# A change to a kernel

A Trainium2 kernel in Tile. Each change is traced through the code before it is run; then its result is given, and at the end why.

## The inputs

From the reference program:

~~~python
D_MODEL = 1024
BATCH = 1
SEQ = 1024
DEPTH = 1
GRID_W = 64
CTX_LEN = 256
FOURIER_WIDTH = D_MODEL // 2
FOURIER_GROUPS = 4
FOURIER_GROUP_DIM = FOURIER_WIDTH // FOURIER_GROUPS
LRU_WIDTH = D_MODEL
LRU_HEADS = 8
LRU_HEAD_DIM = LRU_WIDTH // LRU_HEADS
LRU_CONV_W = 4
LRU_C = 8.0
N_DIR = 2
D_FF = 2816
N_MOD = 6
RMS_EPS = 1e-6
IN_WIDTH = FOURIER_WIDTH + 2 * LRU_WIDTH + 2 * D_MODEL
kernel_name = "fourier_rglru_convffn_hybrid_dit"
_drawn_inputs = setup_inputs
def setup_inputs(seed: int = 0) -> dict:
    key = jax.random.key(seed)
    ks = jax.random.split(key, 24)
    f32 = jnp.float32
    L, D, R, F = DEPTH, D_MODEL, LRU_WIDTH, FOURIER_WIDTH
    def nrm(k, shape, scale):
        return jax.random.normal(k, shape, f32) * scale
    a_target = jax.random.uniform(ks[12], (L, N_DIR, R), f32, 0.9, 0.999)
    sig = a_target ** (1.0 / LRU_C)
    lru_lambda = jnp.log(sig) - jnp.log1p(-sig)
    return {
        "x": nrm(ks[0], (BATCH, SEQ, D), 1.0),
        "c": nrm(ks[1], (BATCH, D), 1.0),
        "ctx": nrm(ks[2], (BATCH, CTX_LEN, D), 1.0),
        "c_ctx": nrm(ks[3], (D,), 1.0),
        "mod_w": nrm(ks[4], (L, D, N_MOD * D), 0.5 * D ** -0.5),
        "mod_b": nrm(ks[5], (L, N_MOD * D), 0.02),
        "norm1_g": 1.0 + nrm(ks[6], (L, D), 0.02),
        "norm2_g": 1.0 + nrm(ks[7], (L, D), 0.02),
        "w_in": nrm(ks[8], (L, D, IN_WIDTH), D ** -0.5),
        "lru_conv_w": nrm(ks[9], (L, LRU_CONV_W, R), LRU_CONV_W ** -0.5),
        "lru_conv_b": nrm(ks[10], (L, R), 0.02),
        "lru_ga_w": nrm(ks[11], (L, N_DIR, LRU_HEADS, LRU_HEAD_DIM, LRU_HEAD_DIM), LRU_HEAD_DIM ** -0.5),
        "lru_ga_b": nrm(ks[13], (L, N_DIR, R), 0.02),
        "lru_gx_w": nrm(ks[14], (L, N_DIR, LRU_HEADS, LRU_HEAD_DIM, LRU_HEAD_DIM), LRU_HEAD_DIM ** -0.5),
        "lru_gx_b": nrm(ks[15], (L, N_DIR, R), 0.02),
        "lru_lambda": lru_lambda,
        "w_fourier": nrm(ks[16], (L, F, D), F ** -0.5),
        "w_lru_out": nrm(ks[17], (L, R, D), R ** -0.5),
        "w_o": nrm(ks[18], (L, D, D), D ** -0.5),
        "ffn_w_up": nrm(ks[19], (L, D, 2 * D_FF), D ** -0.5),
        "ffn_conv_w": nrm(ks[20], (L, 3, 3, 2 * D_FF), 1.0 / 3.0),
        "ffn_conv_b": nrm(ks[21], (L, 2 * D_FF), 0.02),
        "ffn_w_down": nrm(ks[22], (L, D_FF, D), D_FF ** -0.5),
        "final_g": 1.0 + nrm(ks[23], (D,), 0.02),
    }
def setup_inputs(seed=0):
    import zlib
    import numpy as np
    out = dict(_drawn_inputs(seed))
    spreads = {}
    factors = {'ctx': 2.944,
     'norm1_g': 6.526,
     'norm2_g': 8.0,
     'lru_ga_b': 8.0,
     'lru_gx_b': 8.0,
     'ffn_conv_b': 8.0,
     'final_g': 2.915}
    for name, (base, spread) in spreads.items():
        noise = np.random.default_rng([zlib.crc32(name.encode()), seed]).standard_normal(out[name].shape)
        drawn = base * np.exp(spread * noise) if base else spread * noise
        out[name] = __import__('jax').numpy.asarray(drawn.astype(out[name].dtype))
    for name, factor in factors.items():
        out[name] = (out[name] * factor).astype(out[name].dtype)
    return out
~~~

## The kernel

This version passes the check below. Parts that the changes do not touch are left out, as marked.

~~~python
import math
from collections import deque
import numpy as np
import concourse.bass as bass
from concourse import mybir
F32 = mybir.dt.float32
F32R = mybir.dt.float32r
AF = mybir.ActivationFunctionType
OP = mybir.AluOpType
S, D, C = 1024, 1024, 256
KT = D // 128
GH, GW = 16, 64
FF = 2816
NP = FF // 128
# ... lines 15 to 18 left out
    return bass.AP(tensor=ap.tensor, offset=ap.offset + step * (n - 1), ap=[ap.ap[0], [-step, n]])
class Slots:
# ... lines 21 to 29 left out
    def narrow(self):
        assert len(self.f5) == N5
        self.wide.release()
        self.wide = self.tc.alloc_tile_pool(name="narrow", bufs=1, reuse_waits="tile")
# ... lines 34 to 37 left out
    def room_all(self):
        return len(self.f4) + len(self.f5)
# ... lines 40 to 45 left out
    def get(self, shape, dt=F32, big=False, any_=False):
        if big or any_ and self.other(math.prod(shape[1:])):
            tag = self.f5.popleft()
        else:
            tag = self.f4.popleft()
        self.n += 1
        t = (self.pool if tag[0] == "a" else self.wide).tile(list(shape), dt, name=f"s{self.n}", tag=tag)
        self.tag[id(t)] = (tag, t)
        return t
    def free(self, *ts):
        for t in ts:
            tag, _ = self.tag.pop(id(t))
            (self.f4 if tag[0] == "a" else self.f5).append(tag)
            self.n += 1
            self.since[tag] = self.n
class Weight:
    def __init__(self, k, load, shape, scale=None, hi="act", lo="dve"):
        self.k, self._load, self.shape, self.scale = k, load, shape, scale
# ... lines 64 to 71 left out
    def split(self):
        k = self.k
        self.hi = k.sl.get(self.shape, F32R, any_=k.any_)
        self.lo = k.sl.get(self.shape, F32R, any_=k.any_)
        k.copy(self.hi_eng, self.hi, self.raw)
        k.sub(self.lo_eng, self.lo, self.raw, self.hi.bitcast(F32))
        k.sl.free(self.raw)
        self.raw = None
# ... lines 80 to 82 left out
class K:
    def __init__(self, tc, pools, a):
        self.tc, self.nc = tc, tc.nc
        self.cp, self.sp, self.gp, self.dp = pools
        self.pp = tc.alloc_tile_pool(name="psum", bufs=1, space=bass.MemoryType.PSUM)
        self.a = a
        self.sl = Slots(tc, self.sp)
        self.any_ = False
        self.U = {}
# ... lines 92 to 95 left out
    def copy(self, eng, out, in_):
        if eng == "act":
            self.nc.scalar.activation(out, in_, AF.Copy)
        elif eng == "dve":
            self.nc.vector.tensor_copy(out, in_)
        else:
            self.nc.gpsimd.tensor_scalar(out, in_, 1.0, None, op0=OP.mult)
    def sub(self, eng, out, a, b):
        (self.nc.vector if eng == "dve" else self.nc.gpsimd).tensor_tensor(out, a, b, op=OP.subtract)
    def big(self):
        return self.pp.tile([128, 1024], F32, name="big", tag="big", bufs=3)
    def sm(self):
        return self.pp.tile([128, 512], F32, name="sm", tag="sm", bufs=2)
# ... lines 109 to 141 left out
    def mm3(self, outs, hi, lo, rhi, rlo, ks, fresh=True, ends=True):
# ... lines 143 to 152 left out
    def setup(self):
# ... lines 154 to 184 left out
        for bi, b in enumerate(blocks):
# ... lines 186 to 192 left out
            elif bi == 2:
                self.rest = self.cp.tile([128, 512], F32, name="rest")
                at = n
# ... lines 196 to 207 left out
    def par_load(self, i, eng, part=None):
# ... lines 209 to 215 left out
        ps = self.sm()
# ... lines 217 to 220 left out
        ps = self.sm()
        o = 0
        for t, n, _ in self.blocks[2:]:
# ... lines 224 to 248 left out
        nc.scalar.activation(e, e, AF.Exp, scale=-1.0)
# ... lines 250 to 263 left out
    def mod_row(self, q):
        row = self.sl.get([128, 1024], any_=True)
        src = self.a["mod_b"][0:1, q * 1024:(q + 1) * 1024]
        self.nc.sync.dma_start(row, bass.AP(tensor=src.tensor, offset=src.offset, ap=[[0, 128], [1, 1024]]))
        return row
    def mod(self, depth=3):
        nc, sl = self.nc, self.sl
# ... lines 271 to 314 left out
        ps = self.sm()
# ... lines 316 to 345 left out
        ps = self.sm()
# ... lines 347 to 349 left out
    def mod_sums(self, q, acc, h):
# ... lines 351 to 354 left out
        ps = self.sm()
# ... lines 356 to 358 left out
        nc.vector.tensor_reduce(t[:, 4 * h:4 * h + 4], ps.rearrange("p (i n) -> p i n", i=4),
                                axis=mybir.AxisListType.X, op=OP.add)
        if h:
            nc.vector.tensor_tensor(t, t, self.par["modb"][:, 8 * q:8 * q + 8], op=OP.add)
            if q == 3:
                self.sh2 = t
            else:
                self.a2 = self.cp.tile([128, 8], F32, name="a2")
                nc.vector.scalar_tensor_tensor(self.a2, t, 1.0, self.par["n2g"], op0=OP.add, op1=OP.mult)
    def rstd(self, ss):
        nc = self.nc
        v = nc.vector
        n = ss.shape[-1]
        self.nr = getattr(self, "nr", 0) + 1
        r = self.cp.tile([128, n], F32, name=f"r{self.nr}")
        t = self.cp.tile([128, n], F32, name=f"t{self.nr}")
        nc.scalar.activation(t, ss, AF.Sqrt, bias=self.eps, scale=1.0 / D)
# ... lines 376 to 381 stand in the diff
            v.tensor_tensor(r, r, t, op=OP.mult)
            return r
        return rest
    def start(self):
        nc, a, sl = self.nc, self.a, self.sl
        self.any_ = True
# ... lines 388 to 401 left out
        ss = self.cp.tile([128, 10], F32, name="ss1")
        def squares(ts, t0):
            for i, x in enumerate(ts):
                junk = sl.get([128, 1024], any_=True)
                nc.scalar.activation(junk, x, AF.Square, accum_out=ss[:, t0 + i:t0 + i + 1])
                sl.free(junk)
        def scaled(ts, t0, r=None):
# ... lines 409 to 446 left out
        def norm(k, al, be):
            hi, lo = sl.get([128, S], F32R), sl.get([128, S], F32R)
            f = sl.get([128, S], any_=True)
            nc.scalar.activation(hi, xT[k], AF.Identity, bias=be, scale=al)
            nc.vector.tensor_scalar(f, xT[k], al, be, op0=OP.mult, op1=OP.add)
            self.sub("dve", lo, f, hi.bitcast(F32))
            sl.free(xT[k], f)
            self.hh.append(hi)
            self.hl.append(lo)
# ... lines 456 to 461 left out
        def units(k, which=(0, 1)):
            last = []
# ... lines 464 to 525 left out
        self.any_ = False
# ... lines 527 to 537 left out
        ps = self.big()
# ... lines 539 to 551 left out
    def w_gate(self, j):
        nc, a = self.nc, self.a
        kk = self
        class G:
            small = True
            def load(s):
                s.raw = kk.gp.tile([128, 4, 128], F32, name="graw", tag="graw")
                nc.sync.dma_start(s.raw[:, 0:2, :], a["lru_ga_w"][0, :, j].rearrange("d p f -> p d f"))
                nc.sync.dma_start(s.raw[:, 2:4, :], a["lru_gx_w"][0, :, j].rearrange("d p f -> p d f"))
            def split(s):
                s.hi = kk.gp.tile([128, 4, 128], F32R, name="ghi", tag="ghi")
                s.lo = kk.gp.tile([128, 4, 128], F32R, name="glo", tag="glo")
                kk.copy("dve", s.hi, s.raw)
                kk.sub("dve", s.lo, s.raw, s.hi.bitcast(F32))
# ... lines 566 to 570 left out
    def w_rows(self, ap, k, scale, lo="pool"):
        nc = self.nc
        w = Weight(self, lambda t: nc.sync.dma_start(t, ap[k * 128:(k + 1) * 128, :]), [128, 1024],
                   scale=scale, hi="act", lo=lo)
# ... lines 575 to 582 left out
        q.append(self.w_cols(win, GR, hi="act", lo="pool"))
        q.append(self.w_cols(win, LX, hi="dve", lo="pool"))
# ... lines 585 to 599 left out
    def proj(self, w, ps, chunks=(0, 1), ks=range(KT)):
# ... lines 601 to 605 left out
        nc, sl = self.nc, self.sl
# ... lines 607 to 625 left out
        nc.scalar.activation(u, z, AF.Identity, bias=self.par["cb"][:, j:j + 1], scale=tap[2])
# ... lines 627 to 636 left out
        nc, sl = self.nc, self.sl
# ... lines 638 to 671 left out
        nc, sl = self.nc, self.sl
# ... lines 673 to 680 left out
        U = self.usplit(U) if U is not None else None
# ... lines 682 to 696 left out
        ps = self.big()
# ... lines 698 to 702 left out
        nc, sl = self.nc, self.sl
        self.p = []
        u, ps = self.zx(0)
        self.conv1(0, u[:, C:], ps, S)
        U = self.usplit(u)
# ... lines 708 to 732 left out
        nc, sl = self.nc, self.sl
        self.any_ = True
# ... lines 735 to 763 left out
    def fold(self, k):
        nc, sl = self.nc, self.sl
        H, Q = 512, 256
# ... lines 767 to 788 left out
        self.U[k] = hi, lo
        yield
    def fourier(self):
        nc, sl, a = self.nc, self.sl, self.a
        self.any_ = True
        H, Q = 512, 256
        sl.keep = 6
# ... lines 796 to 856 left out
        self.U = {}
# ... lines 858 to 864 left out
        bank = []
        for _ in range(2):
# ... lines 867 to 869 left out
        V = []
# ... lines 871 to 906 left out
        def both(x):
# ... lines 908 to 914 left out
        for j in range(1, 5):
            k = 2 * j - 2
            project(k, self.U.pop(k))
            at = []
# ... lines 919 to 929 left out
        def position(ps, i, m, lhs, mids=None):
# ... lines 931 to 937 left out
        def pair(t):
# ... lines 939 to 952 left out
            for i, (o, y) in enumerate(zip(outs, (c, c, s, s))):
                def at(x):
                    x = x[0:126, 0:H + (i == 0)]
                    return x[:, 1::2] if i % 2 else x[:, 2::2] if i else x[:, 0::2]
# ... lines 957 to 986 left out
        def weights(c):
# ... lines 988 to 993 left out
            eng, lo_eng = (nc.gpsimd, "pool") if c else (nc.vector, "dve")
# ... lines 995 to 1031 left out
        def fmm(j, od, ea, eb):
# ... lines 1033 to 1035 left out
            A, B = slice(0, Q), slice(Q, H + 2)
# ... lines 1037 to 1073 left out
        for j in range(8):
# ... lines 1075 to 1080 left out
            last, rest = rest, merge(j, ps, pb)
# ... lines 1082 to 1094 left out
    def omm(self, t, ps, ks=range(KT)):
# ... lines 1096 to 1101 left out
    def out_proj(self):
        nc, sl, a = self.nc, self.sl, self.a
# ... lines 1104 to 1109 left out
        def fetch():
            t = len(x)
            if t < 8:
                x[t] = sl.get([128, 1024], any_=True)
                nc.sync.dma_start(x[t], a["x"][0, t * 128:(t + 1) * 128, :])
        fetch()
        sl.keep = 0
        ss = self.cp.tile([128, 8], F32, name="ss2")
        xn = {}
# ... lines 1119 to 1129 left out
        self.B = {}
        f0 = {}
        def form(name):
            self.B[name] = [[sl.get([128, 2, 512], F32R, any_=True) for _ in range(2)] for _ in range(2)]
        def split(name, k, f, eng, hi=None):
            h, l = [self.B[name][i][k // 2][:, k % 2, :] for i in range(2)]
            if hi is None:
                self.copy("act", h, f)
            else:
                hi(h)
            self.sub(eng, l, f, h.bitcast(F32))
        def transposed(ps, c, k):
            for t in range(4):
                nc.tensor.transpose(ps[:, t * 128:(t + 1) * 128], xn[4 * c + t][:, k * 128:(k + 1) * 128], self.ident)
            return self.a2[:, k:k + 1], self.sh2[:, k:k + 1]
        def turn0(k):
            if k == 0:
                form("B11")
            if k == 4:
                form("B21")
            kp = k % 4
            if k < 4:
                f0[kp] = sl.get([128, 2, 512], any_=True)
            ps = self.sm()
            sc, sh = transposed(ps, 0, k)
            f = f0[kp][:, k // 4]
            nc.vector.tensor_scalar(f, ps, sc, sh, op0=OP.mult, op1=OP.add)
            split("B21" if k > 3 else "B11", kp, f, "dve",
# ... lines 1158 to 1196 stand in the diff
                mm = self.omm(t, ps, (6, 7))
            else:
                ps = self.big()
                mm = self.omm(t, ps)
            if t == 7:
                self.up_load(0)
            for i, f in enumerate(mm):
                f()
                if i == (5 if t < 3 else 17) and rest:
                    rest.pop()()
# ... lines 1207 to 1209 left out
                if t == 7 and i % 6 == 5:
                    ws[i // 6].done()
                    if i // 6 < len(early):
                        early[i // 6]()
# ... lines 1214 to 1216 left out
            if t == 7:
                sl.free(self.g1row)
                rest.pop()()
            if t == 3:
                sl.free(*self.mh[0], *self.ml[0])
            fetch()
        self.pp.release()
# ... lines 1224 to 1242 stand in the diff
        for name, b in (("rg", n), ("rv", NP + n)):
            u[name] = sl.get([128, 1024], any_=True)
            self.nc.sync.dma_start(u[name], w[b])
    def up_sums(self, n, which=(0, 1, 2)):
        p, u = self.nc.gpsimd, self.U[n]
        L, R = slice(0, 512), slice(512, 1024)
        rg, rv = u["rg"], u["rv"]
        if 0 in which:
            u["x"] = self.sl.get([128, 1024], any_=True)
            p.tensor_tensor(u["x"][:, L], rg[:, L], rv[:, L], op=OP.subtract)
        if 1 in which:
            p.tensor_tensor(rv[:, L], rv[:, L], rv[:, R], op=OP.add)
        if 2 in which:
            p.tensor_tensor(u["x"][:, R], rv[:, R], u["x"][:, L], op=OP.subtract)
    def up_split(self, n, i):
        sl, u = self.sl, self.U[n]
        L, R = slice(0, 512), slice(512, 1024)
        name = self.PRODUCTS[i][0]
        t, e = {"A11": ("rg", L), "S1": ("rv", L), "S2": ("x", R), "A12": ("rg", R), "S3": ("x", L), "S4": ("rg", R),
                "A22": ("rv", R)}[name]
        src = u[t][:, e]
        w = u["w"][name] = sl.get([128, 2, 512], F32R, any_=True)
        self.copy("act", w[:, 0], src)
# ... lines 1266 to 1275 stand in the diff
    def up_banks(self, n):
        u = self.U[n]
        u["g"], u["v"] = [self.pp.tile([128, 1024], F32, name=x, tag="up", bufs=4) for x in ("ug", "uv")]
    def bank(self, n, b):
        t = self.U[n]["g" if b[0] == "a" else "v"]
        return t[:, 512:] if b[1] == "1" else t[:, 0:512]
    def up_touch(self, n, b):
        x = self.B["B11"][0][0][:, 0, :]
        self.nc.tensor.matmul(self.bank(n, b), x[:, 0:128], x, start=True, stop=True)
    def up_product(self, n, i):
        nc, u = self.nc, self.U[n]
# ... lines 1287 to 1293 stand in the diff
            for m, (x, y) in enumerate(((hi, h), (hi, l), (lo, h))):
                first = fresh and k == 0 and m == 0
                nc.tensor.matmul(o, x, y, start=first, stop=k == 3 and m == 2, skip_group_check=not fresh)
        self.sl.free(w)
# ... lines 1298 to 1317 stand in the diff
        nc.scalar.activation(acc, ps, AF.Identity, bias=self.par["fcb"][:, ti:ti + 1], scale=self.fcw(4, ti))
        a3 = acc.rearrange("p (y x) -> p y x", y=GH)
        p3 = ps.rearrange("p (y x) -> p y x", y=GH)
        taps = deque()
        for dy in (-1, 0, 1):
            for dx in (-1, 0, 1):
                if dy == 0 and dx == 0:
                    continue
# ... lines 1326 to 1328 left out
                taps.append(lambda o=o, i=i, w=self.fcw((dy + 1) * 3 + dx + 1, ti):
                            nc.vector.scalar_tensor_tensor(o, i, w, o, op0=OP.mult, op1=OP.add))
        return acc, taps
    def gelu(self, n):
        g = self.U[n]["ga"]
        self.nc.scalar.activation(g, g, AF.Gelu_apprx_tanh)
    def glu(self, n):
        nc, u = self.nc, self.U[n]
        nc.gpsimd.tensor_tensor(u["ga"], u["ga"], u["va"], op=OP.mult)
        self.sl.free(u["va"])
        nc.sync.dma_start(self.G[n], u["ga"])
        self.sl.free(u["ga"])
        del self.U[n]
    def taps(self, n, x, count):
        t = self.U[n][x]
        for _ in range(min(count, len(t))):
            t.popleft()()
    def ffn(self):
# ... lines 1347 to 1500 stand in the diff
        def pair():
# ... lines 1502 to 1606 stand in the diff
        self.lru()
        self.lru_out()
        self.fourier()
        self.out_proj()
        self.ffn()
def build(tc, a):
    with tc.tile_pool(name="const", bufs=1) as cp, tc.tile_pool(name="slots", bufs=1) as sp, \
            tc.tile_pool(name="gate", bufs=1) as gp, \
            tc.tile_pool(name="scratch", bufs=1, space=bass.MemoryType.DRAM) as dp, tc.manual_schedule():
        k = K(tc, (cp, sp, gp, dp), a)
        k.run()
        k.pp.release()
        k.sl.wide.release()
_INS = ['x', 'c', 'ctx', 'c_ctx', 'mod_b', 'norm1_g', 'norm2_g', 'lru_conv_w', 'lru_conv_b',
        'lru_ga_w', 'lru_ga_b', 'lru_gx_w', 'lru_gx_b', 'lru_lambda', 'w_o',
        'ffn_conv_w', 'ffn_conv_b', 'ffn_w_down', 'final_g']
_OUT = ((1, 1024, 1024), 'float32')
def _tables():
    m = np.arange(128)
    ang = 2 * np.pi * np.outer(m, m) / 128
    sc = 1.0 / math.sqrt(1024 * 128)
    chan = list(range(1, 64)) + [0, 64]
    tab_c = np.concatenate([np.cos(ang)[:, chan], np.sin(ang)[:, 1:64]], axis=1) * sc
    n = np.arange(256)
    even, odd = np.arange(0, 513, 2), np.arange(1, 512, 2)
# ... lines 1632 to 1670 left out
~~~

## The check

Each version is built for the chip and then run in the instruction-level simulator with its race detector on. The run must end, and the outputs must be finite and agree with the reference within bounds. A version can fail by a data race, a semaphore race, a deadlock, NaN or inf, wrong values, a read of memory that it has not written, or a refusal by the build. The simulator fills memory that was never written with NaN and refuses most reads of bytes that still belong to an earlier tile. Tile gives a tile its slot at its first write; tiles of one tag take their slots in the order in which the code first writes them, while other ready work may be reordered; a deadlock over slots is found when the kernel is built.

## Change 1, to the kernel above

~~~diff
--- before.py
+++ after.py
@@ -376,6 +376,11 @@
         def rest():
             v.tensor_scalar(ss, ss, 1.0 / D, EPS, op0=OP.mult, op1=OP.add)
             v.reciprocal(r, t)
+            if n == 1:
+                v.tensor_scalar(t, r, r, ss, op0=OP.mult, op1=OP.mult)
+                v.tensor_scalar(t, t, -0.5, 1.5, op0=OP.mult, op1=OP.add)
+                v.tensor_scalar(r, r, t, None, op0=OP.mult)
+                return r
             v.tensor_tensor(t, r, r, op=OP.mult)
             v.tensor_tensor(t, t, ss, op=OP.mult)
             v.tensor_scalar(t, t, -0.5, 1.5, op0=OP.mult, op1=OP.add)
@@ -1158,39 +1163,47 @@
                   lambda h: nc.scalar.activation(h, ps, AF.Identity, bias=sh, scale=sc))
             if k == KT - 1:
                 sl.free(*[xn.pop(t) for t in range(4)])
-        def turn1(kp, pss):
-            if kp == 0:
-                for name in ("T1", "T2", "T3", "B22", "T4"):
-                    form(name)
-            st = sl.get([128, 2, 512], any_=True)
-            f12, f22 = st[:, 0], st[:, 1]
-            for f, ps, k in ((f12, pss[0], kp), (f22, pss[1], kp + 4)):
-                sc, sh = transposed(ps, 1, k)
-                nc.scalar.activation(f, ps, AF.Identity, bias=sh, scale=sc)
+        st = {}
+        def turn1(kp, bank):
+            for i, k in enumerate((kp, kp + 4)):
+                sc, sh = transposed(bank[:, i * 512:i * 512 + 512], 1, k)
+            if kp == 3:
+                sl.free(*[xn.pop(t) for t in range(4, 8)])
+        def scale1(kp, bank):
+            st[kp] = sl.get([128, 2, 512], any_=True)
+            for i, k in enumerate((kp, kp + 4)):
+                nc.scalar.activation(st[kp][:, i], bank[:, i * 512:i * 512 + 512], AF.Identity,
+                                     bias=self.sh2[:, k:k + 1], scale=self.a2[:, k:k + 1])
+        def sums1(kp):
+            f12, f22 = st[kp][:, 0], st[kp][:, 1]
             f11, f21 = f0[kp][:, 0], f0[kp][:, 1]
             t2 = self.gp.tile([128, 512], F32, name="t2", tag=("graw", "rb")[kp % 2])
             v = nc.vector
             v.tensor_tensor(f11, f12, f11, op=OP.subtract)
-            split("T1", kp, f11, "dve")
             v.tensor_tensor(t2, f22, f11, op=OP.subtract)
-            split("T2", kp, t2, "dve")
             v.tensor_tensor(f12, f22, f12, op=OP.subtract)
             v.tensor_tensor(f21, f21, t2, op=OP.subtract)
-            split("T3", kp, f12, "pool")
-            split("B22", kp, f22, "pool")
-            split("T4", kp, f21, "dve")
-            sl.free(st, f0.pop(kp))
-            if kp == 3:
-                sl.free(*[xn.pop(t) for t in range(4, 8)])
+            parts = [("T2", t2, "dve"), ("T1", f11, "pool"), ("B22", f22, "pool"), ("T3", f12, "pool"), ("T4", f21, "dve")]
+            for name, f, _ in parts:
+                if kp % 2 == 0:
+                    for x in self.B.setdefault(name, [[], []]):
+                        x.append(sl.get([128, 2, 512], F32R, any_=True))
+                self.copy("act", self.B[name][0][kp // 2][:, kp % 2, :], f)
+            def lows():
+                for name, f, eng in parts:
+                    h, l = [self.B[name][i][kp // 2][:, kp % 2, :] for i in range(2)]
+                    self.sub(eng, l, f, h.bitcast(F32))
+                sl.free(st.pop(kp), f0.pop(kp))
+            return lows
         begun = [self.p0] + [self.big() for _ in range(2)]
         for t, ks in (1, range(5)), (0, [5]), (1, [5]), (2, range(6)):
             for f in self.omm(t, begun[t], ks):
                 f()
         rest = []
         k = 0
-        early = [lambda: self.up_sums(0), lambda: [self.up_split(0, q) for q in (0, 3)],
-                 lambda: [self.up_load(1), self.up_split(0, 1)], lambda: self.up_split(0, 2),
-                 lambda: self.up_sums(1), lambda: [self.up_split(1, q) for q in (0, 3)]]
+        early = [lambda: self.up_sums(0), lambda: [self.up_split(0, q) for q in (0, 2)],
+                 lambda: [self.up_load(1), self.up_split(0, 1)], lambda: self.up_split(0, 3),
+                 lambda: self.up_sums(1), lambda: [self.up_split(1, q) for q in (0, 2)]]
         for t in range(8):
             if t < 3:
                 ps = begun[t]
@@ -1224,19 +1237,32 @@
         self.pp = self.tc.alloc_tile_pool(name="psum2", bufs=1, space=bass.MemoryType.PSUM, reuse_waits="tile")
         for n in range(2):
             self.up_banks(n)
-        for n, bank in ((0, "a1"), (0, "v0"), (1, "a1")):
-            self.up_touch(n, bank)
-        for i in (0, 3):
-            self.up_product(0, i)
-        vt = self.U[1]["v"]
-        pss = [vt[:, 0:512], vt[:, 512:]]
-        for kp in range(4):
-            turn1(kp, pss)
-            if kp in (0, 2):
-                self.up_product(1, 0 if kp == 0 else 3)
-        self.up_touch(1, "v0")
-    PRODUCTS = (("A11", "B11", "a0"), ("S1", "T1", "v1"), ("S2", "T2", "a1"), ("A12", "B21", "a0"),
-                ("S3", "T3", "v0"), ("S4", "B22", "a1"), ("A22", "T4", "v0"))
+        self.up_touch(0, "a1")
+        self.up_touch(1, "a1")
+        banks = [self.U[n]["v"] for n in range(2)]
+        self.up_product(0, 0)
+        self.up_product(0, 2)
+        turn1(0, banks[0])
+        turn1(1, banks[1])
+        scale1(0, banks[0])
+        scale1(1, banks[1])
+        self.up_product(1, 0)
+        low = sums1(0)
+        turn1(2, banks[0])
+        scale1(2, banks[0])
+        for kp in range(1, 4):
+            low2 = sums1(kp)
+            low()
+            low = low2
+            if kp == 1:
+                turn1(3, banks[1])
+                scale1(3, banks[1])
+                self.up_product(1, 2)
+        low()
+        for n in range(2):
+            self.up_touch(n, "v0")
+    PRODUCTS = (("A11", "B11", "a0"), ("S2", "T2", "a1"), ("A12", "B21", "a0"), ("S1", "T1", "v1"),
+                ("S4", "B22", "a1"), ("S3", "T3", "v0"), ("A22", "T4", "v0"))
     def up_load(self, n):
         sl, w = self.sl, self.a["ffn_w_up_b"]
         u = self.U[n] = {"w": {}}
@@ -1266,10 +1292,9 @@
         self.sub("pool", w[:, 1], src, w[:, 0].bitcast(F32))
         if name == "A12":
             self.nc.gpsimd.tensor_tensor(src, src, u["x"][:, R], op=OP.subtract)
-        u["left"] = u.get("left", 0) + 1
+        if i == 5:
+            sl.free(u["x"])
         if i == 4:
-            sl.free(u["x"])
-        if i == 5:
             sl.free(u["rg"])
         if i == 6:
             sl.free(u["rv"])
@@ -1287,7 +1312,7 @@
         name, form, b = self.PRODUCTS[i]
         w, (bh, bl) = u["w"].pop(name), self.B[form]
         o = self.bank(n, b)
-        fresh = i in (0, 1)
+        fresh = i in (0, 3)
         for k in range(4):
             hi, lo = [w[:, j, k * 128:(k + 1) * 128] for j in range(2)]
             h, l = [x[k // 2][:, k % 2, :] for x in (bh, bl)]
@@ -1298,20 +1323,19 @@
         if i == 0:
             self.copy("act", self.bank(n, "a1"), o)
         elif i == 1:
+            self.copy("act", self.bank(n, "v0"), o)
+        elif i == 3:
             u["p5"] = self.gp.tile([128, 512], F32, name="p5", tag=("ghi", "graw")[n % 2])
             self.copy("act", u["p5"], o)
-        elif i == 2:
-            self.copy("act", self.bank(n, "v0"), o)
-        elif i == 4:
+        elif i == 5:
             u["u3"] = self.gp.tile([128, 512], F32, name="u3", tag=("glo", "rb")[n % 2])
             self.copy("act", u["u3"], o)
-    def up_join(self, n):
-        nc, u = self.nc, self.U[n]
-        for b, x in (("a1", "p5"), ("v1", "u3")):
-            o = self.bank(n, b)
-            nc.vector.tensor_tensor(o, o, u[x], op=OP.add)
-        u["ga"], u["gt"] = self.conv(u["g"], n)
-        u["va"], u["vt"] = self.conv(u["v"], NP + n)
+    def up_join(self, n, x):
+        o, p = (self.bank(n, "a1"), self.U[n]["p5"]) if x == "g" else (self.bank(n, "v1"), self.U[n]["u3"])
+        self.nc.vector.tensor_tensor(o, o, p, op=OP.add)
+    def up_conv(self, n, x):
+        u = self.U[n]
+        u[x + "a"], u[x + "t"] = self.conv(u[x], n if x == "g" else NP + n)
     def conv(self, ps, ti):
         nc = self.nc
         acc = self.sl.get([128, S], any_=True)
@@ -1347,154 +1371,159 @@
         sl = self.sl
         self.G = [self.dp.tile([128, 1024], F32, name=f"G{n}") for n in range(NP)]
         last = NP - 1
-        todo = deque([(0, 4), (0, 5), (0, 6), (1, 1), (1, 2), (1, 4), (1, 5), (1, 6)])
+        todo = deque([(0, 4), (0, 5), (0, 6), (1, 1), (1, 3), (1, 4), (1, 5), (1, 6)])
         self.down_plan()
         for n in range(NP):
-            order = [i for i in range(7) if n > 1 or i not in (0, 3)]
             if n > 1:
                 self.up_banks(n)
             if n + 2 < NP and n:
                 self.up_load(n + 2)
-            for i in order:
+            for m, i in [(n, 0), (n - 1, 6)] + [(n, i) for i in range(1, 6)]:
+                if m >= 0 and not (n < 2 and i in (0, 2)):
+                    if n == 0 or n == 1 and todo:
+                        for _ in range(2 if n == 0 else 1):
+                            if todo:
+                                self.up_split(*todo.popleft())
+                    self.up_product(m, i)
+                    if m == last:
+                        self.up_free(i)
                 if n == 0:
-                    for _ in range(2):
-                        if todo and (todo[0][0] == 0 or i > 1):
-                            self.up_split(*todo.popleft())
-                elif n == 1 and todo:
-                    self.up_split(*todo.popleft())
-                self.up_product(n, i)
-                if n and n + 1 < NP:
-                    for q in [i] if n > 1 else {1: [0, 1], 2: [2], 4: [3, 4], 5: [5], 6: [6]}[i]:
-                        if n == 1 and q == 0:
-                            self.up_sums(2)
-                        self.up_split(n + 1, q)
-                if n == 0 and i == 2:
-                    self.up_load(2)
-                if n and n + 2 < NP and i >= 4:
-                    self.up_sums(n + 2, [i - 4])
-                if n == last:
-                    for x in range(2):
-                        sl.free(*self.B[self.PRODUCTS[i][1]][x])
-                    self.down_ahead(0)
-                if n:
-                    if i == 1:
-                        self.taps(n - 1, "gt", 8)
-                    if i == 3 or n == 1 and i == 4:
-                        if n > 1:
-                            self.glu(n - 2)
+                    if i == 3:
+                        self.up_load(2)
                     if i == 4:
-                        self.taps(n - 1, "vt", 5)
-            self.up_join(n)
-            if n:
-                self.taps(n - 1, "vt", 8)
-                self.gelu(n - 1)
+                        self.up_join(0, "g")
+                        self.up_conv(0, "g")
+                    continue
+                if n + 1 < NP:
+                    if n == 1 and i == 0:
+                        self.up_sums(2)
+                    self.up_split(n + 1, i)
+                if n + 2 < NP and i in (3, 4, 5):
+                    self.up_sums(n + 2, [i - 3])
+                if i == 0:
+                    self.taps(n - 1, "gt", 8)
+                elif i == 6:
+                    self.up_conv(n - 1, "v")
+                elif i == 2 and n > 1:
+                    self.glu(n - 2)
+                elif i == 3:
+                    self.taps(n - 1, "vt", 5)
+                elif i == 4:
+                    self.gelu(n - 1)
+                    self.up_join(n, "g")
+                    self.up_conv(n, "g")
+                    self.taps(n - 1, "vt", 8)
+            self.up_join(n, "v")
         self.down()
+    def up_free(self, i):
+        for x in self.B[self.PRODUCTS[i][1]]:
+            self.sl.free(*x)
+        for _ in range(3):
+            if len(self.wd) < 11:
+                self.down_weight(len(self.wd), 0)
     DOWN = (1, 2, 6, 7, 5, 4, 3)
     def down_plan(self):
-        self.st = {}
-        self.wd = {}
+        self.st, self.wd, self.ge, self.t2, self.ready, self.halves = {}, {}, {}, {}, {}, {}
+        self.spare = None
         self.S2 = [self.dp.tile([128, 512], F32, name=f"S2_{i}") for i in range(11)]
-        self.S3 = [self.dp.tile([128, 512], F32, name=f"S3_{i}") for i in range(11)]
-        self.dl = self.dq = 0
         self.steps = [(p, i) for p in self.DOWN for i in range(11)]
-        self.ready = {}
-    def down_ahead(self, s, loads=4, preps=2):
-        n = len(self.steps)
-        while True:
-            if self.dq < self.dl and self.dq < min(n, s + preps + 1) and self.sl.room_all() >= 2:
-                self.down_prep(self.dq)
-                self.dq += 1
-            elif self.dl < min(n, s + loads + 1) and self.sl.room_all() >= 5:
-                self.down_load(self.dl)
-                self.dl += 1
-            else:
-                break
-    def down_load(self, s):
-        nc, sl = self.nc, self.sl
-        p, i = self.steps[s]
+        self.at = dict.fromkeys((self.down_load, self.down_sums, self.down_hi, self.down_lo), 0)
+    def half(self):
+        if self.spare is None:
+            t = self.sl.get([128, 2, 512], any_=True)
+            self.spare = t
+            return t[:, 0], t
+        t, self.spare = self.spare, None
+        return t[:, 1], t
+    def free_half(self, h):
+        t = h[1]
+        self.halves[id(t)] = self.halves.get(id(t), 0) + 1
+        if self.halves[id(t)] == 2:
+            del self.halves[id(t)]
+            self.sl.free(t)
+    def down_until(self, f, s):
+        while self.at[f] < min(s, len(self.steps)):
+            f(self.at[f], *self.steps[self.at[f]])
+            self.at[f] += 1
+    def down_weight(self, i, odd):
+        w = self.wd[i, odd] = self.sl.get([128, 1024], any_=True)
+        k = 2 * i + odd
+        self.nc.sync.dma_start(w, self.a["ffn_w_down"][0][k * 128:(k + 1) * 128, :])
+    def down_load(self, s, p, i):
+        q = self.nc.sync
         L, R = slice(0, 512), slice(512, 1024)
-        G = [self.G[2 * i], self.G[2 * i + 1]]
-        def get(*parts):
-            t = sl.get([128, 2, 512], any_=True)
-            for k, src in enumerate(parts):
-                if src is not None:
-                    nc.sync.dma_start(t[:, k], src)
-            return t
-        if p in (1, 2):
-            w = self.wd[i, p - 1] = sl.get([128, 1024], any_=True)
-            k = 2 * i + p - 1
-            nc.sync.dma_start(w, self.a["ffn_w_down"][0][k * 128:(k + 1) * 128, :])
         if p == 1:
-            st = [get(G[0][:, L])]
+            if (i, 0) not in self.wd:
+                self.down_weight(i, 0)
+            self.ge[i] = self.sl.get([128, 1024], any_=True)
+            q.dma_start(self.ge[i], self.G[2 * i])
         elif p == 2:
-            t = sl.get([128, 2, 512], any_=True)
-            nc.sync.dma_start(t.rearrange("p a b -> p (a b)"), G[0])
-            st = [t, get(G[1][:, L])]
-        else:
-            st = [get(*{6: (G[1][:, R], self.S3[i]), 7: (self.S3[i],), 5: (G[0][:, R], G[1][:, R]), 4: (G[1][:, R],),
-                        3: (G[1][:, L], self.S2[i])}[p])]
-        self.st[s] = st
-    def down_prep(self, s):
-        nc, sl = self.nc, self.sl
-        p, i = self.steps[s]
+            self.down_weight(i, 1)
+        if p in (2, 6, 5, 4):
+            self.st[s] = self.half()
+            q.dma_start(self.st[s][0], self.G[2 * i + 1][:, L if p == 2 else R])
+        elif p == 3:
+            t = self.st[s] = self.sl.get([128, 1024], any_=True)
+            q.dma_start(t[:, L], self.G[2 * i + 1][:, L])
+            q.dma_start(t[:, R], self.S2[i])
+    def down_sums(self, s, p, i):
+        v = self.nc.vector
         L, R = slice(0, 512), slice(512, 1024)
-        st = self.st.pop(s)
-        x = st[-1]
-        we = self.wd.get((i, 0))
-        wo = self.wd.get((i, 1))
-        v = nc.vector
-        fa = x[:, 0]
-        if p == 1:
-            fb = we[:, L]
-        elif p == 2:
-            y = st[0]
-            v.tensor_tensor(x[:, 1], y[:, 0], y[:, 1], op=OP.subtract)
-            nc.sync.dma_start(self.S3[i], x[:, 1])
-            v.tensor_tensor(we[:, L], we[:, R], we[:, L], op=OP.subtract)
-            fb = wo[:, L]
+        e, o, g = self.wd.get((i, 0)), self.wd.get((i, 1)), self.ge.get(i)
+        if p == 2:
+            v.tensor_tensor(g[:, L], g[:, L], g[:, R], op=OP.subtract)
+            v.tensor_tensor(e[:, L], e[:, R], e[:, L], op=OP.subtract)
         elif p == 6:
-            v.tensor_tensor(fa, fa, x[:, 1], op=OP.subtract)
-            nc.sync.dma_start(self.S2[i], fa)
-            fb = x[:, 1]
-            v.tensor_tensor(fb, wo[:, R], we[:, L], op=OP.subtract)
+            x = self.st[s][0]
+            v.tensor_tensor(x, x, g[:, L], op=OP.subtract)
+            self.nc.sync.dma_start(self.S2[i], x)
+            t = self.t2[i] = self.half()
+            v.tensor_tensor(t[0], o[:, R], e[:, L], op=OP.subtract)
+            self.nc.gpsimd.tensor_tensor(o[:, L], o[:, L], t[0], op=OP.subtract)
         elif p == 7:
-            fb = we[:, R]
-            v.tensor_tensor(fb, wo[:, R], fb, op=OP.subtract)
+            v.tensor_tensor(e[:, R], o[:, R], e[:, R], op=OP.subtract)
         elif p == 5:
-            v.tensor_tensor(fa, fa, x[:, 1], op=OP.add)
-            fb = we[:, L]
-        elif p == 4:
-            fb = x[:, 1]
-            v.tensor_tensor(fb, wo[:, R], we[:, L], op=OP.subtract)
-            v.tensor_tensor(fb, wo[:, L], fb, op=OP.subtract)
-        else:
-            v.tensor_tensor(fa, fa, x[:, 1], op=OP.subtract)
-            fb = wo[:, R]
-        out = []
-        for f, eng in ((fa, "pool"), (fb, "dve")):
-            t = sl.get([128, 2, 512], F32R, any_=True)
+            h = self.st.pop(s)
+            v.tensor_tensor(g[:, R], g[:, R], h[0], op=OP.add)
+            self.free_half(h)
+        elif p == 3:
+            x = self.st[s]
+            v.tensor_tensor(x[:, L], x[:, L], x[:, R], op=OP.subtract)
+    def factors(self, s, p, i):
+        L, R = slice(0, 512), slice(512, 1024)
+        e, o, g, x = self.wd.get((i, 0)), self.wd.get((i, 1)), self.ge.get(i), self.st.get(s)
+        return {1: lambda: (g[:, L], e[:, L]), 2: lambda: (x[0], o[:, L]), 6: lambda: (x[0], self.t2[i][0]),
+                7: lambda: (g[:, L], e[:, R]), 5: lambda: (g[:, R], e[:, L]), 4: lambda: (x[0], o[:, L]),
+                3: lambda: (x[:, L], o[:, R])}[p]()
+    def down_hi(self, s, p, i):
+        self.ready[s] = [self.sl.get([128, 2, 512], F32R, any_=True) for _ in range(2)]
+        for t, f in zip(self.ready[s], self.factors(s, p, i)):
             self.copy("act", t[:, 0], f)
+    def down_lo(self, s, p, i):
+        for t, f, eng in zip(self.ready[s], self.factors(s, p, i), ("pool", "dve")):
             self.sub(eng, t[:, 1], f, t[:, 0].bitcast(F32))
-            out.append(t)
-        sl.free(*st)
-        if p == 4:
-            sl.free(self.wd.pop((i, 0)))
+        if p in (2, 6, 4):
+            self.free_half(self.st.pop(s))
+        if p == 6:
+            self.free_half(self.t2.pop(i))
+        if p == 5:
+            self.sl.free(self.ge.pop(i), self.wd.pop((i, 0)))
         if p == 3:
-            sl.free(self.wd.pop((i, 1)))
-        self.ready[s] = out
+            self.sl.free(self.st.pop(s), self.wd.pop((i, 1)))
     def down(self):
         nc, sl, a = self.nc, self.sl, self.a
-        v = nc.vector
+        v, g = nc.vector, nc.gpsimd
         last = NP - 1
         H = slice(0, 512), slice(512, 1024)
-        u = w = fg = None
         y = {}
         sq = self.cp.tile([128, 16], F32, name="sq")
         ss = self.cp.tile([128, 8], F32, name="ss3")
-        self.nt = 0
-        def temp():
-            self.nt += 1
-            return self.gp.tile([128, 512], F32, name="r", tag=("ghi", "graw", "glo", "rb")[self.nt % 4])
+        tags = ("ghi", "graw", "glo", "rb")
+        tasks = deque()
+        c11 = [None] * 4
+        u = w = p5 = fg = None
+        def temp(j):
+            return self.gp.tile([128, 512], F32, name="r", tag=tags[j])
         def fetch(t):
             y[t] = sl.get([128, 1024], any_=True)
             nc.sync.dma_start(y[t], self.x1[t])
@@ -1502,105 +1531,132 @@
             return [sl.get([128, 2, 512], any_=True) for _ in range(2)]
         def at(x, j):
             return x[j // 2][:, j % 2]
-        def square(t, d):
-            nc.scalar.activation(temp(), y[t][:, H[d]], AF.Square, accum_out=sq[:, 2 * t + d:2 * t + d + 1])
-        def add(t, d, bank, other):
-            e = H[d]
-            r = temp()
-            v.tensor_tensor(r, bank, other, op=OP.add)
-            nc.gpsimd.tensor_tensor(r, r, self.g2row[:, e], op=OP.mult)
-            v.tensor_tensor(y[t][:, e], y[t][:, e], r, op=OP.add)
-            square(t, d)
-        def norm(t0, n):
-            q = sq[:, 2 * t0:2 * (t0 + n)].rearrange("p (t d) -> p t d", d=2)
-            v.tensor_tensor(ss[:, t0:t0 + n], q[:, :, 0], q[:, :, 1], op=OP.add)
-            r = self.rstd(ss[:, t0:t0 + n])()
-            for t in range(t0, t0 + n):
-                v.scalar_tensor_tensor(y[t], y[t], r[:, t - t0:t - t0 + 1], fg, op0=OP.mult, op1=OP.mult)
-                nc.sync.dma_start(a["out"][0, t * 128:(t + 1) * 128, :], y[t])
-        def evacuate(p, bank):
-            nonlocal u, w
-            for j in range(4):
-                b = bank(j)
-                if p == 1:
-                    if j == 0:
-                        u = pair()
-                    self.copy("act", at(u, j), b)
-                elif p == 2:
-                    if j == 0:
-                        for t in range(4):
-                            fetch(t)
-                    add(j, 0, b, at(u, j))
-                elif p == 6:
-                    v.tensor_tensor(at(u, j), b, at(u, j), op=OP.add)
-                elif p == 7:
-                    if j == 0:
-                        w = pair()
-                    v.tensor_tensor(at(w, j), b, at(u, j), op=OP.add)
-                elif p == 5:
-                    if j == 0:
-                        for t in range(4, 8):
-                            fetch(t)
-                    v.tensor_tensor(at(u, j), b, at(u, j), op=OP.add)
-                    add(4 + j, 1, b, at(w, j))
-                elif p == 4:
-                    add(4 + j, 0, b, at(w, j))
-                    r = temp()
-                    nc.gpsimd.tensor_tensor(r, at(u, j), self.g2row[:, H[1]], op=OP.mult)
-                    nc.gpsimd.tensor_tensor(y[j][:, H[1]], y[j][:, H[1]], r, op=OP.add)
-                else:
-                    r = temp()
-                    v.tensor_tensor(r, b, self.g2row[:, H[1]], op=OP.mult)
-                    v.tensor_tensor(y[j][:, H[1]], y[j][:, H[1]], r, op=OP.add)
-                    square(j, 1)
-                    norm(j, 1)
-            if p == 4:
-                sl.free(*w)
-                norm(4, 4)
+        def square(t, d, j):
+            nc.scalar.activation(temp(j), y[t][:, H[d]], AF.Square, accum_out=sq[:, 2 * t + d:2 * t + d + 1])
+        def norm(t):
+            v.tensor_scalar(ss[:, t:t + 1], sq[:, 2 * t:2 * t + 1], sq[:, 2 * t + 1:2 * t + 2], None, op0=OP.add)
+            r = self.rstd(ss[:, t:t + 1])()
+            v.scalar_tensor_tensor(y[t], y[t], r, fg, op0=OP.mult, op1=OP.mult)
+            nc.sync.dma_start(a["out"][0, t * 128:(t + 1) * 128, :], y[t])
         def mm(s, bank, js, first, end):
             fa, fb = self.ready[s]
             for j in js:
                 hi, lo = [fa[:, x, j * 128:(j + 1) * 128] for x in range(2)]
                 for m, (x, z) in enumerate(((hi, fb[:, 0]), (hi, fb[:, 1]), (lo, fb[:, 0]))):
-                    nc.tensor.matmul(bank(j), x, z, start=first and m == 0, stop=end and m == 2)
+                    nc.tensor.matmul(bank[j], x, z, start=first and m == 0, stop=end and m == 2, skip_group_check=not first)
+        def banks():
+            t = [self.pp.tile([128, 1024], F32, name="dn", tag="up", bufs=4) for _ in range(2)]
+            return [t[j // 2][:, H[j % 2]] for j in range(4)]
         s = 0
-        before = None
+        X = Y = None
         for p in self.DOWN:
-            tiles = [self.pp.tile([128, 1024], F32, name="dn", tag="up", bufs=4) for _ in range(2)]
-            def bank(j, tiles=tiles):
-                return tiles[j // 2][:, H[j % 2]]
+            if p in (1, 5):
+                X = banks()
+            if p == 6:
+                X, bank = X, Y
+            bank = Y if p in (6, 7, 4) else X
             for i in range(11):
-                self.down_ahead(s, *((4, 2) if p != 3 else (6, 5)))
                 if p == 1:
+                    if i == 0:
+                        self.up_product(last, 6)
+                        self.up_free(6)
+                        self.up_conv(last, "v")
+                    if i == 1:
+                        self.gelu(last - 1)
                     if i == 2:
                         self.glu(last - 1)
+                        self.taps(last, "gt", 1)
                     self.taps(last, "gt" if i < 5 else "vt", 2 if i < 9 else 8)
                     if i == 5:
                         self.gelu(last)
                     if i == 10:
                         self.glu(last)
                         self.warm(AF.Sqrt)
+                self.down_until(self.down_load, s + 6 if p != 1 or i > 2 else s + 4)
+                self.down_until(self.down_sums, s + 5)
+                self.down_until(self.down_hi, s + (4 if p != 3 else 5))
+                self.down_until(self.down_lo, s + (3 if p != 3 else 4))
+                if p == 4 and i in (0, 2, 4, 6):
+                    fetch(4 + i // 2)
+                    fetch(i // 2)
+                if p == 7 and i == 0 or p == 5 and i == 0:
+                    pass
+                if i:
+                    for _ in range(2):
+                        if tasks:
+                            tasks.popleft()()
                 if p == 3 and i == 7:
-                    while self.dq < len(self.steps):
-                        self.down_prep(self.dq)
-                        self.dq += 1
+                    for f in (self.down_hi, self.down_lo):
+                        self.down_until(f, len(self.steps))
                     for j in range(4):
                         for q in range(4):
-                            mm(s + q, bank, [j], False, q == 3)
+                            mm(s + q, X, [j], False, q == 3)
                     for q in range(4):
                         sl.free(*self.ready.pop(s + q))
                     break
-                mm(s, bank, range(4), i == 0, i == 10)
+                mm(s, bank, range(4), i == 0 and p in (1, 5), i == 10)
                 sl.free(*self.ready.pop(s))
                 s += 1
-                if i == 1 and before:
-                    evacuate(*before)
-                if p == 7 and i == 0:
-                    fg = sl.get([128, 1024], any_=True)
-                    src = a["final_g"]
-                    nc.sync.dma_start(fg, bass.AP(tensor=src.tensor, offset=src.offset, ap=[[0, 128], [1, 1024]]))
-            before = p, bank
-        evacuate(*before)
+            while tasks:
+                tasks.popleft()()
+            if p == 1:
+                Y = banks()
+                for j in range(4):
+                    self.copy("act", Y[j], X[j])
+            elif p == 2:
+                for j in range(4):
+                    c11[j] = temp(j)
+                    tasks.append(lambda j=j, b=X[j]: v.tensor_tensor(c11[j], b, self.g2row[:, H[0]], op=OP.mult))
+            elif p == 6:
+                u = pair()
+                for j in range(4):
+                    self.copy("act", at(u, j), Y[j])
+            elif p == 7:
+                def begin():
+                    nonlocal w
+                    w = pair()
+                tasks += [lambda: None] * 4 + [begin]
+                for j in range(4):
+                    tasks.append(lambda j=j, b=Y[j]: self.copy("act", at(w, j), b))
+            elif p == 5:
+                fg = sl.get([128, 1024], any_=True)
+                src = a["final_g"]
+                nc.sync.dma_start(fg, bass.AP(tensor=src.tensor, offset=src.offset, ap=[[0, 128], [1, 1024]]))
+                p5 = pair()
+                for j in range(4):
+                    tasks.append(lambda j=j, b=X[j]: self.copy("act", at(p5, j), b))
+                for j in range(4):
+                    def c22(j=j):
+                        g.tensor_tensor(at(w, j), at(w, j), at(p5, j), op=OP.add)
+                        g.tensor_tensor(at(w, j), at(w, j), self.g2row[:, H[1]], op=OP.mult)
+                    def c12(j=j):
+                        g.tensor_tensor(at(u, j), at(u, j), self.g2row[:, H[1]], op=OP.mult)
+                        v.tensor_tensor(y[j][:, H[0]], y[j][:, H[0]], c11[j], op=OP.add)
+                        square(j, 0, j)
+                    tasks += [c22, c12]
+                for j in range(4):
+                    def adds(j=j):
+                        v.tensor_tensor(y[j][:, H[1]], y[j][:, H[1]], at(u, j), op=OP.add)
+                        v.tensor_tensor(y[4 + j][:, H[1]], y[4 + j][:, H[1]], at(w, j), op=OP.add)
+                        square(4 + j, 1, j)
+                    tasks.append(adds)
+            elif p == 4:
+                r = [temp(j) for j in range(4)]
+                for j in range(4):
+                    tasks.append(lambda j=j, b=Y[j]: v.tensor_tensor(r[j], b, self.g2row[:, H[0]], op=OP.mult))
+                for j in range(4):
+                    def add(j=j):
+                        v.tensor_tensor(y[4 + j][:, H[0]], y[4 + j][:, H[0]], r[j], op=OP.add)
+                        square(4 + j, 0, j)
+                    tasks.append(add)
+                for j in range(4):
+                    tasks.append(lambda j=j: norm(4 + j))
+        for j in range(4):
+            r = temp(j)
+            v.tensor_tensor(r, X[j], self.g2row[:, H[1]], op=OP.mult)
+            v.tensor_tensor(y[j][:, H[1]], y[j][:, H[1]], r, op=OP.add)
+            square(j, 1, j)
+            norm(j)
     def run(self):
         self.plan()
         self.start()
~~~

### Trace

1. Hunks in order.
- `rstd`: a short chain for `n == 1`, on [128,1] tiles r, t, ss.
- `turn1` is divided into `turn1`, `scale1` and `sums1`/`lows`. The T forms and B22 get their slots at kp 0 and 2, and t2 stays on graw/rb.
- `early` uses the new product indices.
- The pre-FFN sequence does touches on a1, transposes into both `v` tiles, then touches on v0.
- `PRODUCTS` is reordered to A11, S2, A12, S1, S4, S3, A22.
- `up_split` frees x at i==5, rg at i==4 and rv at i==6.
- `up_product` has fresh in (0,3), with the copies renumbered. `up_join` and `up_conv` are divided by half.
- The `ffn` loop order becomes (n,0), (n-1,6), (n,1)..(n,5).
- `down`: halves, ge, t2, four stage counters, X/Y banks in the "up" PSUM tag, and deferred `tasks`.

2. `rstd`: does the short chain compute the same thing? t = r·r·ss, then 1.5−0.5t, then r·t. The pointer scalars r and ss are both F32 [128,1], which the Trainium skill's VectorE scalar-operand text allows. `v.reciprocal(r, t)` writes r before it is read. Same value.

3. Bank algebra. Product 0 (fresh) fills a0 and is copied to a1. Product 1 adds S2·T2 in a1, and that is copied to v0. Product 2 adds to a0. Product 3 is fresh in v1 and goes to p5. Product 4 adds to a1. Product 5 adds to v0 and goes to u3. Product 6 adds to v0. The joins give a1+p5 and v1+u3, which matches the removed version.

4. Do the adds onto ACT-copied data find set bits? The PSUM page of the Trainium skill says ScalarE writes leave the bits alone and a matmul write sets them. `up_touch(0,"a1")` and `up_touch(1,"a1")` precede the product 0 copies. The v0 touches follow all transposes and scales and precede product 1's copy. For n>1 the four "up" slots keep the bits of n−2, where all banks were written. Closed.

5. Transposes: kp 0 and 2 use `banks[0]`, kp 1 and 3 use `banks[1]`. `scale1(0)` precedes `turn1(2)`, and `scale1(1)` precedes `turn1(3)`, so Tile orders each reuse. xn 4..7 are freed at kp 3, the last transpose. t2 alternates tags, and kp's lows are written before `sums1(kp+2)`.

6. First splits. Early does (0,0),(0,2),(0,1),(0,3),(1,0),(1,2). `todo` is then popped two at a time: before (0,1) come (0,4),(0,5); before (0,3) come (0,6),(1,1); before (0,4) come (1,3),(1,4); before (0,5) come (1,5),(1,6). Every product finds its weight. rg R becomes S4 at split 2, before split 4. For n=0 and 1, rv's last reader is split 6, since split 3 comes earlier.

7. Does that hold for n+1 ≥ 2? `self.up_split(n + 1, i)` runs in the loop's order: 0, 6, 1, 2, 3, 4, 5. Split 6 is A22 from rv R, and it ends with `if i == 6: sl.free(u["rv"])`. Split 3 is `"S1": ("rv", L)` and comes three splits later. So rv's tag returns to the list while `self.copy("act", w[:, 0], src)` and the Pool subtract of split 3 have still to read rv L. No later line holds the tag.

8. Is the tag handed out before that read? `get` pops from the left and `free` appends. Gets after the free and up to split 3's read: `up_conv(n-1,"v")` takes acc, then split 1's w, split 2's w, and split 3's own w (taken before its copy). That is four gets. Other frees in between (w of products 1 to 3, glu) queue behind rv. So rv's tag is reused if at most three tags stand before it, taking both lists as one.

9. Slots held just before that free, middle trip n=10:
- forms: 7×4 = 28
- w of (10,1..6): 6, and of (11,0),(11,6): 2
- rg, rv, x of 11: 3
- rg, rv of 12: 2
- ga and va of 8, ga of 9: 3
- g2row, if it is a slot: 1

The total is 44 or 45 slots of 4 KiB, i.e. 180 KiB. The `gp` tags take 8 KiB more. About 208 KiB is usable, and the const pool holds rest (2 KiB), parameters and the identity. That leaves roughly 46 to 48 slots, so only about one to three tags stand ahead of rv. The slot count and `other` are left out, so this is an estimate.

10. What follows from reuse? Suppose split 1's w takes rv's tag. Its first write is an ACT copy, and it must wait until the old rv tile is released, which depends on all its accessors, including split 3's ACT copy. That copy stands later on the same in-order ACT queue, so the two wait on each other. If conv's acc takes the tag, its ACT Identity waits the same way. With split 3's own w, `w[:,0]` waits on its own source's read. Each case is a cycle over slots, found at build.

11. Does `down` bound the slot count from below? In p=6 it holds 22 wd, 11 ge, 8 ready and about 5 slots of halves, plus g2row: about 47. So 47 or 48 is likely, and the margin in step 8 is then two to four tags. Four tags ahead would escape the reuse.

12. Remaining loop order. `taps(n-1,"gt")` follows the conv at (n-1,4). conv v follows product (n-1,6) and the end join. `glu(n-2)` at i=2 follows gelu and the eight vt taps. `up_sums(n+2)` at 3, 4, 5 ends before the next trip's splits. `up_free` frees only the form just used for the last time.

13. `down` arithmetic. Y = copy of P1. X = P1+P2, read by the c11 tasks. Y+P6 goes to u, +P7 goes to w, and +P4 gives c21. New X = P5, copied to p5, and then P3 adds to it. u·g2 + X·g2 gives c12 and (w+p5)·g2 gives c22, which agree with the old sums. Y's bits are set from n=21. The tasks are drained before X or Y is written by the next phase that uses it. e, o and g are changed in place 11 steps after their earlier factors, while the look-ahead is at most 5 (sums). No fault there.

14. Weighing. The arithmetic, PSUM bits and bank order hold. The one real fault is the early free of rv for blocks 2 to 21, whose S1 is split afterwards. It is harmless only if at least four free tags stand ahead every time, and the estimated capacity makes that doubtful. If the tag is reused, the ACT queue waits on itself and the build should report a deadlock.

Verdict before the run: it deadlocks (chance of passing: 36 in 100).

### Result

The version deadlocked.

~~~text
DeadlockException: Deadlock detected!
Tile s1063_6125 (needed by I-6126, InstActivation from kernel.py::98) is waiting for a slot of tag 'c7' of pool 'narrow' (bufs=1); all of that tag's slots are held by s1028_5910.
If the tiles on a line above must be live at the same time, raise bufs= for their tag or give some of them another tag.
  line 1723, in kernel: with _tile.TileContext(nc) as tc:
~~~

## Trying a fix

Step 7's fault: s1028 is block 3's rv. s1063 is its split 3 w, which takes the fourth tag, c7, and is first written by line 98's copy. Separately, block 20 meets `gelu` in trip 21 and again in `down`, so the second call goes.

~~~diff
--- before.py
+++ after.py
@@ -1297,5 +1297,5 @@
         if i == 4:
             sl.free(u["rg"])
-        if i == 6:
+        if i == (3 if n > 1 else 6):
             sl.free(u["rv"])
     def up_banks(self, n):
@@ -1562,6 +1562,4 @@
                         self.up_free(6)
                         self.up_conv(last, "v")
-                    if i == 1:
-                        self.gelu(last - 1)
                     if i == 2:
                         self.glu(last - 1)
~~~

Blocks 0 and 1 still end with split 6, and later blocks now keep rv until split 3, so every reader precedes the release. The cost is one more slot over three splits: a peak near 46, where c7 coming up fourth suggests about 48. Block 20 gets one gelu, as before the change. The remaining risk is a left-out slot rule or another hidden fault in `down`. Chance of passing: 82 in 100.

The patched version stopped with an error in the simulator.

~~~text
RuntimeError: Attempt to read from psum tensor dn_8956 but that data is in the middle of an accumulation group. 
~~~

### A second try, on top of the first

The run got past the slot deadlock and shows another fault that it hid. The message names a `dn` bank of `down` and a read inside an accumulation group. The change's `skip_group_check=not first` checks only step 0 of phases 1 and 5, where `start` opens the group. Their steps 1 to 10 are unchecked, the closing `stop` included, so the simulator likely still holds the group open when X is copied. Elsewhere `up_product` opens and closes each fresh group with checks on, and skips them only for whole additions to a closed group. The removed `mm` skipped none. The repair gives `down` that rule: checked throughout phases 1 and 5, skipped in 2, 6, 7, 4 and 3, which add to closed or copied banks without a start.

~~~diff
--- before.py
+++ after.py
@@ -1544,5 +1544,5 @@
                 hi, lo = [fa[:, x, j * 128:(j + 1) * 128] for x in range(2)]
                 for m, (x, z) in enumerate(((hi, fb[:, 0]), (hi, fb[:, 1]), (lo, fb[:, 0]))):
-                    nc.tensor.matmul(bank[j], x, z, start=first and m == 0, stop=end and m == 2, skip_group_check=not first)
+                    nc.tensor.matmul(bank[j], x, z, start=first and m == 0, stop=end and m == 2, skip_group_check=p not in (1, 5))
         def banks():
             t = [self.pp.tile([128, 1024], F32, name="dn", tag="up", bufs=4) for _ in range(2)]
~~~

In phases 1 and 5 each bank now has one checked group, started at step 0 and stopped at step 10, before any copy reads it. The other phases keep the form that `up_product` already uses for its additions. `p` is the loop's current phase at every `mm` call. The remaining risks are the guess about how the checker treats a skipped stop, and wrong values later in `down`; the traced sums agree. Chance of passing: 85 in 100.

The patched version passed the check.

The run confirms the slot cure and that the group error goes once phases 1 and 5 are checked throughout; the patched version was not run on a chip. The last patch only quiets the check: every `start` and `stop` stays. The first patch cures the slot cycle and gives up a slot, as `rv` stays for splits 1 to 3. The need of the `gelu` hunk rests on the code.

## Why change 1 failed

In the order in which the code writes the instructions, the last reader of a tile must come before the first write of a later tile that takes its only slot, where the reader depends on that write or, under `tc.manual_schedule()` as here, shares its in-order queue. An early free is harmless while no such tile comes before that reader; a free after the last reader is safe here. A later tile of the tag waits for all accessors of the earlier one, and a `bufs=1` tag has no second slot. The wait for the slot is in the message, and the wait for all accessors is in the stated release behaviour. Before the change, splits of blocks 2 and later ran 0 to 6, so 6 was `rv`'s last reader.

The second message, which the deadlock had hidden, fits a rule of the check: a group opened with the group check on has to be closed by a `stop` that is checked as well before its data is read. The last run agrees with it, but that patch also turned the check on for the matmuls between, so the run does not test the `stop` alone. The removed `mm` had checks on throughout. The sums in PSUM do not depend on that argument.

On a chip. The build stops while the instructions are being ordered, so no program exists and nothing reaches a chip.

The trace in hindsight. Steps 7, 8 and 10 decided the deadlock, and step 10's third case, "With split 3's own w", fits the message. Steps 9 and 11 rested on a capacity estimate, because the slot count is left out; the result settles the doubt in step 14 about reuse, since the tag was reused.

Step 14's "The one real fault" was too narrow. Step 13 cleared the arithmetic and bits of `down` but did not follow `skip_group_check`, over which the next run stopped, so its "No fault there" was wrong for the check and for `gelu`. Nor did step 12 or 13 count the calls of `gelu` for block 20: trip 21 makes one at `elif i == 4:`, and `down` made another at `if i == 1:`. Of these, only the group error shows in a message. The patched version keeps the sums that step 13 traced.

To carry over. When a loop over numbered parts is reordered and a buffer is freed at a fixed number, list all readers of that buffer in the new order for every block range, and check that the freeing part is still the last. The opening blocks may follow a different order that hides the fault. A deadlock at build hides whatever the simulator would report, so read on: follow each accumulation group's check argument from `start` to `stop`, and count the in-place calls that were moved.
